# A change to a kernel

A Trainium2 kernel in raw Bass. Each change is traced through the code before it is run; then its result is given, and at the end why.

## The inputs

From the reference program:

~~~python
D_MODEL = 1024
BATCH = 1
SEQ = 1024
DEPTH = 1
HEAD_DIM = 64
GDN_HEADS = 6
GDN_DIM = GDN_HEADS * HEAD_DIM
GDN_CONV = 4
GDN_CHUNK = 64
NSA_HEADS = 6
NSA_KV_HEADS = 2
NSA_GROUP = NSA_HEADS // NSA_KV_HEADS
NSA_DIM = NSA_HEADS * HEAD_DIM
NSA_KV_DIM = NSA_KV_HEADS * HEAD_DIM
CMP_STRIDE = 16
CMP_LEN = 2 * CMP_STRIDE
SEL_BLOCK = 64
SEL_TOPK = 8
WINDOW = 512
Q_BLOCK = 128
CONV_CH = 256
CONV_WIDTH = 31
MIX_DIM = GDN_DIM + NSA_DIM + CONV_CH
D_FF = 2816
FFN_CONV = 3
ROPE_THETA = 10000.0
EPS = 1e-6
NEG = -1e30
FORCE = 1e4
SPLIT_SIZES = (GDN_DIM, GDN_DIM, GDN_DIM, GDN_DIM, GDN_HEADS, GDN_HEADS,
               NSA_DIM, NSA_KV_DIM, NSA_KV_DIM, NSA_KV_DIM, NSA_KV_DIM, NSA_KV_DIM, NSA_KV_DIM,
               3 * NSA_HEADS, 2 * CONV_CH)
IN_DIM = sum(SPLIT_SIZES)
kernel_name = "hybrid_gdn_nsa_conformer_block"
_drawn_inputs = setup_inputs
def setup_inputs(seed: int = 0) -> dict:
    key = jax.random.key(seed)
    ks = jax.random.split(key, 26)
    f32 = jnp.float32
    nrm = lambda k, shape, sc: jax.random.normal(k, shape, f32) * sc
    gain = lambda k, n: 1.0 + 0.05 * jax.random.normal(k, (DEPTH, n), f32)
    dt = jnp.exp(jax.random.uniform(ks[10], (DEPTH, GDN_HEADS), f32, math.log(1e-3), math.log(1e-1)))
    return {
        "x": jax.random.normal(ks[0], (BATCH, SEQ, D_MODEL), f32),
        "positions": (jnp.arange(SEQ, dtype=jnp.int32)[None, :]
                      + jax.random.randint(ks[1], (BATCH, 1), 0, SEQ, dtype=jnp.int32)),
        "norm_mix_pre": gain(ks[2], D_MODEL),
        "norm_mix_post": gain(ks[3], D_MODEL),
        "norm_ffn_pre": gain(ks[4], D_MODEL),
        "norm_ffn_post": gain(ks[5], D_MODEL),
        "w_in": nrm(ks[6], (DEPTH, D_MODEL, IN_DIM), D_MODEL ** -0.5),
        "w_out": nrm(ks[7], (DEPTH, MIX_DIM, D_MODEL), MIX_DIM ** -0.5),
        "gdn_conv_w": nrm(ks[8], (DEPTH, GDN_CONV, 3 * GDN_DIM), GDN_CONV ** -0.5),
        "gdn_a_log": jnp.log(jax.random.uniform(ks[9], (DEPTH, GDN_HEADS), f32, 1.0, 16.0)),
        "gdn_dt_bias": dt + jnp.log(-jnp.expm1(-dt)),
        "gdn_norm_g": gain(ks[11], HEAD_DIM),
        "nsa_cmp_wk": nrm(ks[12], (DEPTH, CMP_LEN, HEAD_DIM, HEAD_DIM), (CMP_LEN * HEAD_DIM) ** -0.5),
        "nsa_cmp_wv": nrm(ks[13], (DEPTH, CMP_LEN, HEAD_DIM, HEAD_DIM), (CMP_LEN * HEAD_DIM) ** -0.5),
        "nsa_cmp_pe_k": nrm(ks[14], (DEPTH, CMP_LEN, HEAD_DIM), 0.02),
        "nsa_cmp_pe_v": nrm(ks[15], (DEPTH, CMP_LEN, HEAD_DIM), 0.02),
        "cc_dw_w": nrm(ks[16], (DEPTH, CONV_WIDTH, CONV_CH), CONV_WIDTH ** -0.5),
        "cc_dw_b": nrm(ks[17], (DEPTH, CONV_CH), 0.02),
        "cc_ln_g": gain(ks[18], CONV_CH),
        "cc_ln_b": nrm(ks[19], (DEPTH, CONV_CH), 0.02),
        "ffn_w_up": nrm(ks[20], (DEPTH, D_MODEL, 2 * D_FF), D_MODEL ** -0.5),
        "ffn_conv_w": nrm(ks[21], (DEPTH, FFN_CONV, 2 * D_FF), FFN_CONV ** -0.5),
        "ffn_w_down": nrm(ks[22], (DEPTH, D_FF, D_MODEL), D_FF ** -0.5),
    }
def setup_inputs(seed=0):
    import zlib
    import numpy as np
    out = dict(_drawn_inputs(seed))
    spreads = {}
    factors = {'nsa_cmp_pe_k': 22.322, 'nsa_cmp_pe_v': 4.584, 'cc_dw_b': 3.027, 'cc_ln_b': 5.28}
    for name, (base, spread) in spreads.items():
        noise = np.random.default_rng([zlib.crc32(name.encode()), seed]).standard_normal(out[name].shape)
        drawn = base * np.exp(spread * noise) if base else spread * noise
        out[name] = __import__('jax').numpy.asarray(drawn.astype(out[name].dtype))
    for name, factor in factors.items():
        out[name] = (out[name] * factor).astype(out[name].dtype)
    return out
~~~

## The kernel

This version passes the check below. Parts that the changes do not touch are left out, as marked.

~~~python
import math
from contextlib import ExitStack
import numpy as np
import concourse.bass as bass
from concourse import mybir
F32 = mybir.dt.float32
BF16 = mybir.dt.bfloat16
I32 = mybir.dt.int32
F32R = mybir.dt.float32r
ACT = mybir.ActivationFunctionType
ALU = mybir.AluOpType
AX = mybir.AxisListType
P = 128
S = 1024
D = 1024
NT = S // P
KD = D // P
HD = 64
GH = 6
GDIM = GH * HD
CH = 64
NH = 6
KV = 2
# ... lines 24 to 33 left out
DFF = 2816
NF = DFF // P
# ... lines 36 to 61 left out
        self.arena = arena
    def view(self, at, shape, dtype=F32):
        words = int(np.prod(shape)) // (2 if dtype == BF16 else 1)
        v = self.arena[:, at:at + words]
        if dtype != F32:
            v = v.bitcast(dtype)
        if len(shape) > 1:
            names = " ".join(f"d{i}" for i in range(len(shape)))
            v = v.rearrange(f"p ({names}) -> p {names}", **{f"d{i}": n for i, n in enumerate(shape)})
        return v
# ... lines 72 to 78 left out
        self.sem, self.n = sem, 0
# ... lines 80 to 85 left out
SPLIT_W = 1.0 / 64
def inv_freq():
    return (1.0 / (np.float32(THETA) ** (np.arange(0, HD, 2, dtype=np.float32) / np.float32(HD)))).astype(np.float32)
PC_GMIX, PC_GFFN, PC_GCONV, PC_CCW, PC_CCB, PC_LNG, PC_LNB, PC_GNG = 0, 8, 16, 52, 114, 116, 118, 120
# ... lines 90 to 112 left out
    for t, kind, kv in GROUPS:
# ... lines 114 to 125 left out
    at, places, after = 0, [], []
# ... lines 127 to 161 left out
    "vccocwcccwcmpppmwwopp"
)
_next = {name: iter(steps) for name, steps in THREADS.items()}
# ... lines 165 to 170 stand in the diff
    "qkv_st": ("prow_in", 224),
    "qk_in0": ("pos_in", 64),
# ... lines 173 to 188 left out
    "up_hi": ("w_hi", 36),
    "up_tap": ("tm_act", 16),
    "up_silu": ("cu_out", 4),
# ... lines 192 to 198 stand in the diff
    "v_hn": ("v_hn", 0),
    "wo_lv": ("conv_done", 9),
    "wo_used": ("b_dm", 16),
    "up_c1": ("rot_mul", 16),
    "up_conv": ("up_conv", 0),
    "f_y": ("cc_ag", 8),
    "wo_lo": ("w_lo", 28),
    "x1": ("h_lo", 8),
# ... lines 207 to 213 stand in the diff
    "xr_in0": ("x_in0", 32),
    "xr_in1": ("x_in1", 32),
    "xr_in2": ("gmix_in", 16),
    "up_st0": ("x_in2", 32),
# ... lines 218 to 222 left out
    "dn_st3": ("w_st3", 64),
    "x1r0": ("x_in0", 80),
# ... lines 225 to 232 stand in the diff
        def sem(name):
            if name not in sem_names:
                sem_names[name] = ctx.enter_context(nc.semaphore(name))
            return sem_names[name]
        def late(name, value=0):
            early, base = LATE[name]
            return sem(early), base + value
        arena_at = -(-nc.sbuf_base // 32) * 32
        arena = ctx.enter_context(nc.sbuf_tensor("arena", [P, 53200], F32))
        R = Regions(arena)
# ... lines 243 to 245 left out
        def rounded(name, at, shape):
            return shaped(nc.alloc_sbuf_tensor_at(name, [P, math.prod(shape)], F32R, offset=arena_at + 4 * at), shape)
        def plain(name, at, shape):
            return shaped(nc.alloc_sbuf_tensor_at(name, [P, math.prod(shape)], F32, offset=arena_at + 4 * at), shape)
        psum = ctx.enter_context(nc.psum_tensor("psum", [P, 8, 512], F32))
# ... lines 251 to 444 left out
        wo_q = [rounded(f"wo_q{c}", w + 1024, [D]) for c, w in enumerate(wo_at)]
        wo_st = [R.view(w, [D]) for w in (48224, 49248)]
        x1 = [R.view(20480 + 1024 * c, [D]) for c in range(2)]
        xr = [R.view(w, [D]) for w in (22528, 23552, 28672)]
# ... lines 449 to 456 stand in the diff
        up_at = (*slot_at[:3], 8192, 12288)
        up_slot = lambda u: 3 + u if u < 2 else u % 3
        up_st = [R.view(w, [KD, P]) for w in up_at]
# ... lines 460 to 481 stand in the diff
        conf_ps = psum[:, 4:8, :].rearrange("p a b -> p (a b)")
        block = ctx.enter_context(nc.Block())
# ... lines 484 to 539 left out
        for t, kind, _ in GROUPS:
# ... lines 541 to 558 left out
            sp.wait_ge(sem("w_lo"), 26)
            compress_load(sp, "nsa_cmp_wk", wck, "wck_in")
            sp.wait_ge(*late("qkv_st", 16 * 9))
            sp.wait_ge(sem("w_lo"), len(PIECES))
# ... lines 563 to 716 left out
        def mixer_act(act):
            flat = lambda x: x.rearrange("p h d -> p (h d)")
            def I0():
# ... lines 720 to 722 left out
                for c in range(2):
                    for par, rows in enumerate((LO, HI)):
                        src = psum[rows, 2, 128 + 64 * c:176 + 64 * c].rearrange("p (t h e) -> p t h e", t=NT, e=2)[:, :, :, par]
# ... lines 726 to 746 left out
                act.wait_ge(sem("g_ss"), t + 1)
                act.activation(rs, ss, ACT.Ln, bias=eps_c).then_inc(sem("g_ln"), 1)
                act.wait_ge(sem("g_ln"), t + 1)
                act.activation(rs, rs, ACT.Exp, scale=-0.5).then_inc(sem("g_rs"), 1)
# ... lines 751 to 770 left out
                    act.wait_ge(sem("c_ss"), t)
# ... lines 772 to 776 left out
                act.wait_ge(sem("c_ss"), t + 1)
# ... lines 778 to 838 left out
        def mixer_dve(v):
# ... lines 840 to 859 left out
                v.tensor_reduce(ss, sq, AX.X, ALU.add).then_inc(sem("g_ss"), 1)
            def A1n(t):
                v.wait_ge(sem("g_rs"), t + 1)
# ... lines 863 to 912 left out
                v.tensor_reduce(ss2, sq2, AX.X, ALU.add).then_inc(sem("c_ss"), 1)
# ... lines 914 to 929 left out
            def Nc1(t):
                v.wait_ge(sem("n_cm"), t + 1)
                ps = heads(psum[:, 4, 0:GDIM])
# ... lines 933 to 998 left out
        def mixer_pe(pe):
# ... lines 1000 to 1065 left out
            def per_chunk(out, lhs, rhs, start=True):
                for h in range(GH):
                    for rows in (LO, HI):
                        ins = pe.matmul(out[rows, h * CH:(h + 1) * CH], lhs[rows, h], rhs[rows, h], start=start, stop=True,
                                        skip_group_check=True)
# ... lines 1071 to 1132 left out
            def B3(t, c):
# ... lines 1134 to 1136 left out
                for h in range(GH):
                    ins = pe.matmul(psum[O_AT[c], 2, h * CH:(h + 1) * CH], QTc[t % 2][rows, h], vn[rows, h], start=False, stop=True,
                                    skip_group_check=True)
# ... lines 1140 to 1152 left out
                pe.wait_ge(sem("q_lo"), t + 1)
# ... lines 1154 to 1320 left out
        def wout_act(act):
# ... lines 1322 to 1336 left out
            def H(t):
                act.wait_ge(*late("v_tp", t + 1))
# ... lines 1339 to 1343 left out
        def wout_dve(v):
            def W1(t):
# ... lines 1346 to 1348 left out
                if t >= 2:
                    v.wait_ge(sem(f"x1_st{t % 2}"), 16 * (t // 2))
# ... lines 1351 to 1360 left out
            def H(t):
                v.wait_ge(*late("v_hi", t + 1))
                v.scalar_tensor_tensor(out=h2_of(h2_q, t), in0=h2_of(h2_p, t), scalar=1.0 - 1.0 / SPLIT_W,
                                       in1=tq_ps(t), op0=ALU.mult, op1=ALU.add).then_inc(late("v_lo")[0], 1)
            wrun(dict(P=W1, N=WN, H=H, S=lambda t: mix_split_lo(v, t)))
        def up_products(pe, u, halves, ks=range(KD)):
            j, g = divmod(u, 2)
# ... lines 1368 to 1374 stand in the diff
            def turn(t):
                pe.wait_ge(*late("v_hn", t + 1))
                if t and t < NT - 1:
                    pe.wait_ge(*late("v_lo", t))
                for k in range(KD):
                    ins = pe.transpose(tq_ps(t)[:, k // HT, k % HT], hn2[t % 3][:, k * P:(k + 1) * P], ident)
                ins.then_inc(late("v_tp")[0], 1)
            def up_begin(u, ks=range(KD)):
                if ks[0] == 0:
                    if u == 0:
                        pe.wait_ge(*late("v_lo", HT))
                    pe.wait_ge(*late("up_lo", u + 1))
# ... lines 1387 to 1410 left out
            up_begin(2, range(HT, KD))
        NU = 2 * NF
        def up_load(sp, u):
# ... lines 1414 to 1423 stand in the diff
                act.wait_ge(*late("up_mm", u - 2))
            act.activation(up_p[up_slot(u)], up_st[up_slot(u)], ACT.Copy, scale=1.0 - SPLIT_W).then_inc(late("up_hi")[0], 1)
        def up_split_lo(pool, u):
            pool.wait_ge(*late("up_hi", u + 1))
            pool.tensor_tensor(up_q[up_slot(u)], up_st[up_slot(u)], up_p[up_slot(u)], ALU.subtract).then_inc(late("up_lo")[0], 1)
        def tap(n, u):
# ... lines 1430 to 1490 stand in the diff
            if k == NF - 1:
                act.wait_ge(*late("dn_t", HT * m + HT))
            else:
                act.wait_ge(*late("dn_mm", (NF - 1) * m + k + 1))
        def dn_split_hi(act, kk):
# ... lines 1496 to 1518 stand in the diff
            v.scalar_tensor_tensor(out=ap_q[kk % 4], in0=ap_p[kk % 4], scalar=1.0 - 1.0 / SPLIT_W, in1=act_rows(kk),
                                   op0=ALU.mult, op1=ALU.add).then_inc(late("ap_lo")[0], 1)
        def down_load(sp, kk):
# ... lines 1522 to 1533 stand in the diff
            def stores(m):
                for t in range(HT * m, HT * m + HT):
                    for c in range(2 if t == NT - 1 else 1):
# ... lines 1537 to 1546 stand in the diff
                if kk == NF + 11:
                    stores(0)
                if kk == NF + 15:
                    sp.wait_ge(sem("stored"), 16 * HT)
# ... lines 1551 to 1553 left out
        def down_act(act):
            act.preload_act_table_set("natural_log_exp_and_others")
            def norm(t):
                act.wait_ge(*late("dn_t", t + 1))
                act.activation(junk2, dn_ps[t % HT], ACT.Square, accum_out=wss[:, t:t + 1]).then_inc(late("f_sq")[0], 1)
                act.wait_ge(*late("f_sq", t + 1))
                act.activation(wrs[:, t:t + 1], wss[:, t:t + 1], ACT.Ln, bias=eps_w, scale=1.0 / D).then_inc(late("f_ln")[0], 1)
                act.wait_ge(*late("f_ln", t + 1))
                act.activation(wrs[:, t:t + 1], wrs[:, t:t + 1], ACT.Exp, scale=-0.5).then_inc(late("f_rs")[0], 1)
# ... lines 1563 to 1570 left out
        def down_dve(v):
            def finish(t):
# ... lines 1573 to 1575 left out
                if t >= HT:
                    v.wait_ge(sem("fin_v"), t - HT + 1)
# ... lines 1578 to 1605 left out
        def down_pe(pe):
# ... lines 1607 to 1619 left out
            for m in range(2):
                k0 = NF * m
                tiles = range(HT * m, HT * m + HT)
                for part in (tiles[:HT - 1], tiles[HT - 1:]):
                    for k in range(2):
                        ready(k0 + k)
# ... lines 1626 to 1633 stand in the diff
                own_k = 4 if m else 2
                for k in range(2, NF - own_k):
                    ready(k0 + k)
# ... lines 1637 to 1646 left out
        def piece_load(sp, n):
            kind, c = PIECES[n]
            st, _ = piece(n)
            if 3 <= n < 22:
                sp.wait_ge(sem("w_lo"), n - 2)
            elif n == 23:
                sp.wait_ge(sem("w_lo"), 23)
            elif n == 24:
                sp.wait_ge(sem("w_lo"), 24)
# ... lines 1656 to 1659 left out
            elif n == 27:
                sp.wait_ge(sem("w_lo"), 25)
# ... lines 1662 to 1665 left out
                    sp.wait_ge(sem("w_hi"), n)
# ... lines 1667 to 1687 left out
                    act.wait_ge(sem("w_lo"), 22)
# ... lines 1689 to 1696 left out
            act.activation(p, st, ACT.Copy, scale=1.0 - SPLIT_W).then_inc(sem("w_hi"), 1)
        def split_lo(pool, n):
            st, (p, q) = piece(n)
            pool.wait_ge(sem("w_hi"), n + 1)
            pool.tensor_tensor(q, st, p, ALU.subtract).then_inc(sem("w_lo"), 1)
# ... lines 1702 to 1710 left out
        def silu(act, c):
            act.wait_ge(sem("conv_done"), c + 1)
            act.activation(y_qkv[c % 3], y_qkv[c % 3], ACT.Silu).then_inc(sem("qkv_ready"), 1)
            if c:
                qkv_store(act, c - 1)
# ... lines 1716 to 1718 left out
        def k_hi(act, t):
# ... lines 1720 to 1723 left out
                .then_inc(sem("k_hi"), 1)
        def k_lo(v, t):
            v.wait_ge(sem("k_hi"), t + 1)
            v.scalar_tensor_tensor(out=ks[t % 2][:, :, 1], in0=ks[t % 2][:, :, 0], scalar=1.0 - 1.0 / SPLIT_W,
                                   in1=kr[t % 2].rearrange("p w (k d) -> p (w k) d", k=KV), op0=ALU.mult, op1=ALU.add)\
                .then_inc(sem("k_lo"), 1)
        def q_hi(act, t):
            act.wait_ge(sem("rot"), 2 * NT + 2 * t + 2)
            act.activation(qs[t][:, :, 0], qtmp[t % 2], ACT.Copy, scale=1.0 - SPLIT_W).then_inc(sem("q_hi"), 1)
        def q_lo(pool, t):
            pool.wait_ge(sem("q_hi"), t + 1)
            pool.tensor_tensor(qs[t][:, :, 1], qtmp[t % 2], qs[t][:, :, 0], ALU.subtract).then_inc(sem("q_lo"), 1)
# ... lines 1736 to 1751 left out
            pe.wait_ge(sem("k_lo"), t + 1)
# ... lines 1753 to 1819 left out
                    pool.wait_ge(sem("w_lo"), AFTER_CM[i][-1] + 1)
# ... lines 1821 to 1825 left out
                    pool.wait_ge(sem("k_lo"), t - 1)
# ... lines 1827 to 1839 left out
                    pool.wait_ge(sem("q_lo"), t - 1)
# ... lines 1841 to 1855 left out
        def _(act):
# ... lines 1857 to 1876 left out
            for i in range(U_KC):
                ps = cm_ps[i % 2]
# ... lines 1879 to 1884 left out
                elif i < U_Z:
# ... lines 1886 to 1889 left out
                    act.activation(y_qkv[c % 3], ps, ACT.Copy,
                                   scale=pcol[:, PC_GCONV + 27 + c:PC_GCONV + 28 + c]).then_inc(sem("tap0"), 1)
# ... lines 1892 to 1899 left out
            for t in range(NT):
                act.wait_ge(sem("tm_done"), t + 1)
                act.activation(val[:, t], tm_bank("KV", t).rearrange("p (w c) -> p w c", w=4)[:, 1:4:2, :], ACT.Copy,
                               scale=1.0 / SPLIT_W).then_inc(sem("tm_act"), 1)
# ... lines 1904 to 1909 left out
            for t in range(NT):
                act.wait_ge(sem("tm_done"), NT + t + 1)
                ps = tm_bank("Q", t)
# ... lines 1913 to 1942 left out
        def _(v):
# ... lines 1944 to 2004 left out
            for i in range(U_KC):
# ... lines 2006 to 2009 left out
                elif U_CONV <= i < U_Z:
                    c = i - U_CONV
                    y, ps = y_qkv[c % 3], cm_ps[i % 2]
# ... lines 2013 to 2021 left out
                            ins.then_inc(sem("conv_done"), 1)
# ... lines 2023 to 2029 left out
            for n in range(2 * NT):
                b, t = divmod(n, NT)
                s = t % 2
                ps = tm_bank(("KV", "Q")[b], t)
# ... lines 2034 to 2037 left out
                    v.wait_ge(sem("k_lo"), NT)
# ... lines 2039 to 2087 left out
        def _(pe):
# ... lines 2089 to 2091 left out
                pe.wait_ge(sem("w_lo"), PIECES.index((kind, c)) + 1)
# ... lines 2093 to 2095 left out
                    pe.wait_ge(sem("conv_done") if i - 2 < U_Z else sem("z_out"), i - 1 - (U_CONV if i - 2 < U_Z else U_Z))
# ... lines 2097 to 2128 left out
            for n, (name, t) in enumerate(TM_STEPS):
# ... lines 2130 to 2136 left out
                for k in range(KD):
                    if t == 0 and k % 2 == 0:
                        pe.wait_ge(sem("w_lo"), 1 + max(PIECES.index((name.lower(), c)) for c in range(k // 2 + 1)))
# ... lines 2140 to 2154 left out
def kernel(**inputs):
# ... lines 2156 to 2159 left out
    for name in INPUTS:
        v = np.ascontiguousarray(inputs[name])
        arrays["in_" + name] = v
        a[name] = nc.dram_tensor("in_" + name, v.shape, mybir.dt.from_np(v.dtype), kind="ExternalInput").ap()
    inv = inv_freq().reshape(1, HD // 2)
    arrays["inv_freq"] = inv
    a["inv"] = nc.dram_tensor("inv_freq", inv.shape, F32, kind="ExternalInput").ap()
# ... lines 2167 to 2172 stand in the diff
~~~

## The check

Each version is built for the chip and then run in the instruction-level simulator with its race detector on. The run must end, and the outputs must be finite and agree with the reference within bounds. A version can fail by a data race, a semaphore race, a deadlock, NaN or inf, wrong values, a read of memory that it has not written, or a refusal by the build. The simulator fills memory that was never written with NaN and refuses most reads of bytes that still belong to an earlier tile.

## Change 1, to the kernel above

~~~diff
--- before.py
+++ after.py
@@ -165,6 +165,12 @@
 MIX = [next(_next[name]) for name in ORDER]
 assert not any(list(left) for left in _next.values())
 HT = NT // 2
+CLASSIC = 3
+MULTS = [(1, CLASSIC)]
+for _j in range(CLASSIC, NF):
+    MULTS += [(i, _j) for i in (5, 6, 2, 7)] + [(1, _j + 1)] * (_j + 1 < NF) + [(i, _j) for i in (4, 3)]
+PRODUCTS = len(MULTS)
+RING = 5
 LATE = {
     "n_cv": ("prow_zeroed", 1),
     "n_ou": ("pos_zeroed", 1),
@@ -192,7 +198,7 @@
     "f_sq": ("ssq", 24),
     "f_ln": ("rms", 16),
     "f_rs": ("tap0", 17),
-    "dn_hi": ("w_hi", 80),
+    "dn_hi": ("w_hi", 36 + 2 * CLASSIC + PRODUCTS),
     "ap_hi": ("rope_tab", 2),
     "ap_lo": ("rot", 40),
     "w_y": ("h_scaled", 8),
@@ -207,7 +213,7 @@
     "v_lo": ("rot", 32),
     "up_lo": ("w_lo", 33),
     "up_prod": ("ident_ready", 2),
-    "dn_lo": ("w_lo", 77),
+    "dn_lo": ("w_lo", 33 + 2 * CLASSIC + PRODUCTS),
     "fin": ("h_lo", 16),
     "wo_st0": ("w_st0", 160),
     "wo_st1": ("w_st1", 112),
@@ -225,8 +231,19 @@
     "x1r1": ("x_in1", 80),
     "x1r2": ("gpost_in", 32),
     "x1r3": ("gp_in", 32),
+    "sw_st0": ("x_in2", 64),
+    "sw_st1": ("x_in3", 64),
+    "t_f": ("k_lo", 8),
+    "t_pool": ("q_lo", 8),
+    "t_hi": ("k_hi", 8),
+    "t_lo": ("q_hi", 8),
+    "s_add": ("g_ss", 8),
+    "c_cp": ("g_rs", 8),
+    "c_add": ("c_ss", 8),
+    "act_st0": ("wck_in", 32),
+    "act_st1": ("wcv_in", 32),
 }
-def build(nc, a, out, scratch, qkv_mid):
+def build(nc, a, out, scratch, qkv_mid, act_mid):
     ctx = ExitStack()
     with ctx:
         sem_names = {}
@@ -449,8 +466,8 @@
         hn2 = xr
         gpost_mix = R.view(32768, [D])
         gffn = R.view(33792, [D])
-        h2_p = rounded("h2_p", 34816, [KD, S])
-        h2_q = rounded("h2_q", 43008, [KD, S])
+        h2_p = rounded("h2_p", 34816, [2, KD, S // 2])
+        h2_q = rounded("h2_q", 43008, [2, KD, S // 2])
         wss, wrs = stat_a[:, 0:2 * NT], stat_b[:, 0:2 * NT]
         act_f = [R.view(w, [S]) for w in [*range(0, 15360, S), *range(20480, 28672, S)]][:NF]
         slot_at = (28672, 31744, 15360, 34816)
@@ -460,22 +477,44 @@
         up_p = [rounded(f"up_p{c}", w + 1024, [KD, P]) for c, w in enumerate(up_at)]
         up_q = [rounded(f"up_q{c}", w + 2048, [KD, P]) for c, w in enumerate(up_at)]
         y_up = [R.view(18432 + 1024 * c, [S]) for c in range(2)]
-        dn_slot = (2, 0, 1, 3)
+        dn_slot = (0, 1, 3, 2)
         dn_st = [R.view(slot_at[c], [D]) for c in dn_slot]
         dn_p = [rounded(f"dn_p{c}", slot_at[c] + 1024, [D]) for c in dn_slot]
         dn_q = [rounded(f"dn_q{c}", slot_at[c] + 2048, [D]) for c in dn_slot]
-        ap_at = (52176, 27648, 37888, 38912)
+        ap_at = (52176, 39936, 37888, 38912)
         ap_p = [rounded(f"ap_p{c}", w, [HT * P]) for c, w in enumerate(ap_at)]
         ap_q = [rounded(f"ap_q{c}", w + HT * P, [HT * P]) for c, w in enumerate(ap_at)]
         gpost_ffn = R.view(40960, [D])
         y_dn = R.view(43008, [NT, D])
         x1r = lambda t: y_dn[:, (t + HT) % NT]
-        junk2 = R.view(39936, [D])
+        junk2 = R.view(41984, [D])
         dn_ps = [psum[:, 2 * c:2 * c + 2, :].rearrange("p a b -> p (a b)") for c in range(HT)]
         tq_ps = lambda t: (psum[:, 6:8, :] if t < NT - 1 else psum[:, 1:4:2, :]).rearrange("p a (k c) -> p a k c", c=P)
-        h2_of = lambda h, t: h[:, :, t * P:(t + 1) * P].rearrange("p (a k) c -> p a k c", a=2)
+        h2_of = lambda h, t: h[:, t // HT, :, t % HT * P:(t % HT + 1) * P].rearrange("p (a k) c -> p a k c", a=2)
         wm_ps = [psum[:, 2 * c:2 * c + 2, :].rearrange("p a b -> p (a b)") for c in range(3)]
         up_ps = [psum[:, 4 * c:4 * c + 4, :].rearrange("p (g a) b -> p g (a b)", g=2) for c in range(2)]
+        HALF = S // 2
+        x_quad = lambda h, kh, th: h[:, th, HT * kh:HT * kh + HT]
+        t_at = {5: 3072, 6: 7168, 7: 11264}
+        t_p = {i: rounded(f"t_p{i}", w, [HT, HALF]) for i, w in t_at.items()}
+        t_q = {i: rounded(f"t_q{i}", w + 2048, [HT, HALF]) for i, w in t_at.items()}
+        t_f = {i: R.view(w, [HT, HALF]) for i, w in ((5, 20480), (7, 22528), (6, 24576), (4, 26624))}
+        x_at = {1: (0, 0), 2: (1, 0), 3: (1, 1), 4: (0, 1)}
+        x_p = {**t_p, **{i: x_quad(h2_p, *q) for i, q in x_at.items()}}
+        x_q = {**t_q, **{i: x_quad(h2_q, *q) for i, q in x_at.items()}}
+        sw = [R.view(w, [2, KD, P]) for w in (28672, 20480)]
+        s_e1 = [R.view(w, [HT, P]) for w in (30720, 22528)]
+        s_e2 = [R.view(w, [HT, P]) for w in (31232, 23040)]
+        w_of = lambda j, g, kh: sw[j % 2][:, g, HT * kh:HT * kh + HT]
+        slab_at = (23552, 24576, 25600, 31744, 32768)
+        slab_p = [rounded(f"slab_p{n}", w, [HT, P]) for n, w in enumerate(slab_at)]
+        slab_q = [rounded(f"slab_q{n}", w + 512, [HT, P]) for n, w in enumerate(slab_at)]
+        c_a = [R.view(w, [S]) for w in (15360, 19456)]
+        c_b = [R.view(w, [S]) for w in (33792, 18432)]
+        y_a = [R.view(w, [S]) for w in (16384, 27648)]
+        y_b = [R.view(w, [S]) for w in (17408, 26624)]
+        mult_ps = lambda i, j: psum[:, 4 * (j % 2) + {1: 0, 6: 0, 7: 0, 4: 0, 2: 1, 5: 2, 3: 2}[i], :]
+        left, right = slice(0, HALF), slice(HALF, S)
         cm_ps = [psum[:, 2 * s:2 * s + 2, :].rearrange("p a b -> p (a b)") for s in range(2)]
         x_ps = [psum[:, 4 + 2 * s:6 + 2 * s, :].rearrange("p a b -> p (a b)") for s in range(2)]
         glu = x_ps
@@ -1368,7 +1407,7 @@
             for k in ks:
                 for w, x in ((up_p[up_slot(u)], h2_p), (up_q[up_slot(u)], h2_q)):
                     for h in halves:
-                        ins = pe.matmul(up_ps[j % 2][:, g, h * 512:(h + 1) * 512], w[:, k], x[:, k, h * 512:(h + 1) * 512],
+                        ins = pe.matmul(up_ps[j % 2][:, g, h * 512:(h + 1) * 512], w[:, k], x[:, h, k],
                                         start=k == 0 and x is h2_p, stop=True, skip_group_check=True)
             return ins
         def wout_pe(pe):
@@ -1414,10 +1453,62 @@
             j, g = divmod(u, 2)
             sp.dma_start(up_st[up_slot(u)], a["ffn_w_up"][0].rearrange("(k p) n -> p k n", p=P)[:, :, j * P + g * DFF:(j + 1) * P + g * DFF])\
                 .then_inc(late(f"up_st{u % 3}")[0], 16)
+        def mult_at(i, j):
+            return MULTS.index((i, j))
+        def mult_done(eng, i, j):
+            eng.wait_ge(*late("up_mm", 2 * CLASSIC + mult_at(i, j) + 1))
+        def part_done(eng, i, j):
+            eng.wait_ge(*late("up_lo", 2 * CLASSIC + mult_at(i, j) + 1))
+        CONV_B, CONV_A = 1, 2
+        def conv_done(eng, j, which):
+            eng.wait_ge(*late("up_conv", 2 * j + which))
+        S_ADDS = (5, 6, 7, 3)
+        def sum_done(eng, i, j):
+            eng.wait_ge(*late("s_add", len(S_ADDS) * (j - CLASSIC) + S_ADDS.index(i) + 1))
+        C_COPIES = [(1, CLASSIC)]
+        for j_ in range(CLASSIC, NF):
+            C_COPIES += [(6, j_), (7, j_)] + [(1, j_ + 1)] * (j_ + 1 < NF) + [(4, j_)]
+        def copy_done(eng, i, j):
+            eng.wait_ge(*late("c_cp", C_COPIES.index((i, j)) + 1))
+        C_ADDS = [x for j_ in range(CLASSIC, NF) for x in ([(3, j_ - 1)] * (j_ > CLASSIC) + [(2, j_), (5, j_)])] + [(3, NF - 1)]
+        def add_done(eng, i, j):
+            eng.wait_ge(*late("c_add", C_ADDS.index((i, j)) + 1))
+        def sum_source(i, j):
+            return {1: w_of(j, 0, 0), 2: w_of(j, 0, 1), 3: s_e1[j % 2], 4: w_of(j, 1, 1), 5: s_e1[j % 2], 6: s_e2[j % 2], 7: w_of(j, 1, 0)}[i]
+        def pair_landed(eng, j):
+            eng.wait_ge(*late(f"sw_st{j % 2}", 32 * ((j - CLASSIC) // 2 + 1)))
+        def pair_load(sp, j):
+            for g in range(2):
+                sp.dma_start(sw[j % 2][:, g], a["ffn_w_up"][0].rearrange("(k p) n -> p k n", p=P)[:, :, j * P + g * DFF:(j + 1) * P + g * DFF])\
+                    .then_inc(late(f"sw_st{j % 2}")[0], 16)
+        def spill(sp, j):
+            sp.wait_ge(*late("up_prod", j + 1))
+            sp.dma_start(act_mid[j], y_b[j % 2]).then_inc(late(f"act_st{j % 2}")[0], 16)
+        def spilled(eng, j):
+            eng.wait_ge(*late(f"act_st{j % 2}", 16 * len([x for x in range(CLASSIC, j + 1) if x % 2 == j % 2])))
         def up_loads(sp):
-            for u in range(3, NU):
+            for u in range(3, 2 * CLASSIC):
                 sp.wait_ge(*late("up_lo", u - 2))
                 up_load(sp, u)
+            sp.wait_ge(*late("t_lo", 2))
+            pair_load(sp, CLASSIC)
+            sp.wait_ge(*late("up_mm", 4))
+            pair_load(sp, CLASSIC + 1)
+            for j in range(CLASSIC, NF):
+                if j + 2 < NF:
+                    part_done(sp, 4, j)
+                    sum_done(sp, 3, j)
+                    pair_load(sp, j + 2)
+                elif j == NF - 2:
+                    part_done(sp, 3, j)
+                    down_load(sp, 0)
+                else:
+                    mult_done(sp, 1, j)
+                    down_load(sp, 2)
+                    mult_done(sp, 6, j)
+                    down_load(sp, 1)
+                if j > CLASSIC:
+                    spill(sp, j - 1)
         def up_split_hi(act, u):
             act.wait_ge(*late(f"up_st{u % 3}", 16 * (u // 3 + 1)))
             if u >= 3:
@@ -1430,61 +1521,294 @@
             j, g = divmod(u, 2)
             col = PC_FCONV + (2 * n + g) * NF + j
             return pcol[:, col:col + 1]
-        def up_y(u):
-            j, g = divmod(u, 2)
-            return act_f[j] if g else y_up[j % 2]
+        def split_mult_hi(act, i, j):
+            n = mult_at(i, j)
+            if n >= RING:
+                act.wait_ge(*late("up_mm", 2 * CLASSIC + n - RING + 1))
+            elif n == 0:
+                act.wait_ge(*late("t_lo", 2))
+            elif n < 3:
+                act.wait_ge(*late("t_lo", 3))
+            else:
+                act.wait_ge(*late("up_mm", 2 * CLASSIC - 1))
+            if i in S_ADDS:
+                sum_done(act, i, j)
+            else:
+                pair_landed(act, j)
+            act.activation(slab_p[n % RING], sum_source(i, j), ACT.Copy, scale=1.0 - SPLIT_W).then_inc(late("up_hi")[0], 1)
+        def split_mult_lo(pool, i, j):
+            n = mult_at(i, j)
+            pool.wait_ge(*late("up_hi", 2 * CLASSIC + n + 1))
+            pool.tensor_tensor(slab_q[n % RING], sum_source(i, j), slab_p[n % RING], ALU.subtract).then_inc(late("up_lo")[0], 1)
         def up_act(act):
             for s in range(2):
                 act.wait_ge(sem(f"x1_st{s}"), 16 * NT // 2)
-            for u in range(NU):
+            def classic_tap(u):
                 j, g = divmod(u, 2)
                 act.wait_ge(*late("up_mm", u + 1))
                 if g == 0 and j >= 2:
                     act.wait_ge(*late("up_prod", j - 1))
-                act.activation(up_y(u), up_ps[j % 2][:, g], ACT.Copy, scale=tap(2, u)).then_inc(late("up_tap")[0], 1)
-                if u + 3 < NU:
-                    up_split_hi(act, u + 3)
+                act.activation(act_f[j] if g else y_up[j % 2], up_ps[j % 2][:, g], ACT.Copy, scale=tap(2, u)).then_inc(late("up_tap")[0], 1)
+            def t_hi(i, n, made, count):
+                act.wait_ge(*late(made, count))
+                if i == 6:
+                    act.wait_ge(*late("up_mm", 1))
+                if i == 7:
+                    act.wait_ge(*late("up_mm", 2))
+                if i == 4:
+                    act.wait_ge(*late("up_mm", 2 * CLASSIC))
+                act.activation(x_p[i], t_f[i], ACT.Copy, scale=SPLIT_W).then_inc(late("t_hi")[0], 1)
+            def silu(j):
+                if j < CLASSIC:
+                    act.wait_ge(*late("up_conv", 2 * j + 1))
+                    y = y_up[j % 2]
                 else:
-                    dn_split_hi(act, u + 3 - NU)
-                if u == NU - 3:
+                    conv_done(act, j, CONV_A)
+                    y = y_a[j % 2]
+                act.activation(y, y, ACT.Silu).then_inc(late("up_silu")[0], 1)
+            def copied(i, j):
+                mult_done(act, i, j)
+                dst = {1: c_a[j % 2][:, left], 6: c_a[j % 2][:, right], 7: c_b[j % 2][:, right], 4: c_b[j % 2][:, left]}[i]
+                if i == 1 and j >= CLASSIC + 2:
+                    conv_done(act, j - 2, CONV_A)
+                if i == 1 and j == CLASSIC:
+                    act.wait_ge(*late("up_prod", 2))
+                if i == 7 and j >= CLASSIC + 2:
+                    conv_done(act, j - 2, CONV_B)
+                if i == 7 and j == CLASSIC:
+                    act.wait_ge(*late("up_prod", 3))
+                act.activation(dst, mult_ps(i, j), ACT.Copy).then_inc(late("c_cp")[0], 1)
+            def tap_b(j):
+                add_done(act, 5, j)
+                copy_done(act, 4, j)
+                if j >= CLASSIC + 2:
+                    spilled(act, j - 2)
+                act.activation(y_b[j % 2], c_b[j % 2], ACT.Copy, scale=tap(2, 2 * j + 1)).then_inc(late("up_tap")[0], 1)
+            def tap_a(j):
+                add_done(act, 3, j)
+                add_done(act, 2, j)
+                if j >= CLASSIC + 2:
+                    act.wait_ge(*late("up_prod", j - 1))
+                act.activation(y_a[j % 2], c_a[j % 2], ACT.Copy, scale=tap(2, 2 * j)).then_inc(late("up_tap")[0], 1)
+            t_hi(5, 0, "t_f", 3)
+            classic_tap(0)
+            up_split_hi(act, 3)
+            classic_tap(1)
+            up_split_hi(act, 4)
+            silu(0)
+            t_hi(7, 1, "t_pool", 1)
+            classic_tap(2)
+            up_split_hi(act, 5)
+            t_hi(6, 2, "t_f", 6)
+            classic_tap(3)
+            silu(1)
+            split_mult_hi(act, *MULTS[0])
+            classic_tap(4)
+            split_mult_hi(act, *MULTS[1])
+            split_mult_hi(act, *MULTS[2])
+            split_mult_hi(act, *MULTS[3])
+            classic_tap(5)
+            split_mult_hi(act, *MULTS[4])
+            copied(1, CLASSIC)
+            t_hi(4, 3, "t_pool", 2)
+            for j in range(CLASSIC, NF):
+                more = j + 1 < NF
+                if j > CLASSIC:
+                    tap_b(j - 1)
+                if more:
+                    split_mult_hi(act, 1, j + 1)
+                if j > CLASSIC:
+                    tap_a(j - 1)
+                else:
+                    silu(CLASSIC - 1)
+                split_mult_hi(act, 4, j)
+                copied(6, j)
+                split_mult_hi(act, 3, j)
+                if more:
+                    split_mult_hi(act, 5, j + 1)
+                else:
+                    dn_split_hi(act, 0)
                     act_split_hi(act, 0)
+                copied(7, j)
+                if j > CLASSIC:
+                    silu(j - 1)
+                if more:
+                    split_mult_hi(act, 6, j + 1)
+                    copied(1, j + 1)
+                    split_mult_hi(act, 2, j + 1)
+                copied(4, j)
+                if more:
+                    split_mult_hi(act, 7, j + 1)
+                else:
+                    dn_split_hi(act, 1)
                     act_split_hi(act, 1)
-                if u == NU - 1:
-                    act_split_hi(act, 2)
-                if g:
-                    act.wait_ge(*late("up_conv", u))
-                    act.activation(y_up[j % 2], y_up[j % 2], ACT.Silu).then_inc(late("up_silu")[0], 1)
+            tap_b(NF - 1)
+            dn_split_hi(act, 2)
+            act_split_hi(act, 2)
+            tap_a(NF - 1)
+            silu(NF - 1)
         def up_pool(pool):
-            for u in range(NU):
+            def prod(j):
+                pool.wait_ge(*late("up_silu", j + 1))
+                pool.wait_ge(*late("up_conv", 2 * j + 2))
+                x, y = (y_up[j % 2], act_f[j]) if j < CLASSIC else (y_a[j % 2], y_b[j % 2])
+                pool.tensor_tensor(y, x, y, ALU.mult).then_inc(late("up_prod")[0], 1)
+            up_split_lo(pool, 3)
+            pool.wait_ge(*late("t_f", 4))
+            pool.tensor_tensor(t_f[7], t_f[6], t_f[7], ALU.subtract).then_inc(late("t_pool")[0], 1)
+            up_split_lo(pool, 4)
+            prod(0)
+            up_split_lo(pool, 5)
+            pool.wait_ge(*late("t_f", 6))
+            pool.tensor_tensor(t_f[4], t_f[4], t_f[6], ALU.subtract).then_inc(late("t_pool")[0], 1)
+            prod(1)
+            for n in range(RING):
+                split_mult_lo(pool, *MULTS[n])
+            for j in range(CLASSIC, NF):
+                more = j + 1 < NF
+                if more:
+                    split_mult_lo(pool, 1, j + 1)
+                if j == CLASSIC:
+                    prod(CLASSIC - 1)
+                split_mult_lo(pool, 4, j)
+                split_mult_lo(pool, 3, j)
+                if more:
+                    split_mult_lo(pool, 5, j + 1)
+                else:
+                    dn_split_lo(pool, 0)
+                if j > CLASSIC:
+                    prod(j - 1)
+                if more:
+                    for i in (6, 2, 7):
+                        split_mult_lo(pool, i, j + 1)
+            dn_split_lo(pool, 1)
+            dn_split_lo(pool, 2)
+            prod(NF - 1)
+        def up_dve(v):
+            def classic_conv(u):
                 j, g = divmod(u, 2)
-                if u + 3 < NU:
-                    up_split_lo(pool, u + 3)
+                ps, y = up_ps[j % 2][:, g], act_f[j] if g else y_up[j % 2]
+                conv(ps, y, u, u + 1)
+            def conv(c, y, u, count):
+                v.wait_ge(*late("up_tap", count))
+                v.scalar_tensor_tensor(out=y[:, 1:S], in0=c[:, 0:S - 1], scalar=tap(1, u), in1=y[:, 1:S],
+                                       op0=ALU.mult, op1=ALU.add).then_inc(late("up_c1")[0], 1)
+                v.wait_ge(*late("up_c1", count))
+                v.scalar_tensor_tensor(out=y[:, 2:S], in0=c[:, 0:S - 2], scalar=tap(0, u), in1=y[:, 2:S],
+                                       op0=ALU.mult, op1=ALU.add).then_inc(late("up_conv")[0], 1)
+            def conv_b(j):
+                conv(c_b[j % 2], y_b[j % 2], 2 * j + 1, 2 * j + CONV_B)
+            def conv_a(j):
+                conv(c_a[j % 2], y_a[j % 2], 2 * j, 2 * j + CONV_A)
+            def whole(i):
+                v.scalar_tensor_tensor(out=t_f[i], in0=x_quad(h2_p, *T_FROM[i]), scalar=1.0 / SPLIT_W - 1.0, in1=x_quad(h2_q, *T_FROM[i]),
+                                       op0=ALU.mult, op1=ALU.add).then_inc(late("t_f")[0], 1)
+            T_FROM = {5: (0, 0), 7: (0, 1), 6: (1, 1), 4: (1, 0)}
+            def t_lo(i, n):
+                v.wait_ge(*late("t_hi", n + 1))
+                v.scalar_tensor_tensor(out=x_q[i], in0=x_p[i], scalar=1.0 - 1.0 / SPLIT_W, in1=t_f[i], op0=ALU.mult, op1=ALU.add)\
+                    .then_inc(late("t_lo")[0], 1)
+            def weight_sum(i, j):
+                if i == 5:
+                    pair_landed(v, j)
+                    if j >= CLASSIC + 2:
+                        part_done(v, 3, j - 2)
+                    out, x, y, op = s_e1[j % 2], w_of(j, 1, 0), w_of(j, 1, 1), ALU.add
+                elif i == 6:
+                    sum_done(v, 5, j)
+                    out, x, y, op = s_e2[j % 2], s_e1[j % 2], w_of(j, 0, 0), ALU.subtract
+                elif i == 7:
+                    sum_done(v, 5, j)
+                    out, x, y, op = w_of(j, 1, 0), w_of(j, 0, 0), w_of(j, 1, 0), ALU.subtract
                 else:
-                    dn_split_lo(pool, u + 3 - NU)
-                if g:
-                    pool.wait_ge(*late("up_silu", j + 1))
-                    pool.wait_ge(*late("up_conv", u + 1))
-                    pool.tensor_tensor(act_f[j], y_up[j % 2], act_f[j], ALU.mult).then_inc(late("up_prod")[0], 1)
-        def up_dve(v):
-            for u in range(NU):
-                j, g = divmod(u, 2)
-                ps, y = up_ps[j % 2][:, g], up_y(u)
-                v.wait_ge(*late("up_tap", u + 1))
-                v.scalar_tensor_tensor(out=y[:, 1:S], in0=ps[:, 0:S - 1], scalar=tap(1, u), in1=y[:, 1:S],
-                                       op0=ALU.mult, op1=ALU.add).then_inc(late("up_c1")[0], 1)
-                v.wait_ge(*late("up_c1", u + 1))
-                v.scalar_tensor_tensor(out=y[:, 2:S], in0=ps[:, 0:S - 2], scalar=tap(0, u), in1=y[:, 2:S],
-                                       op0=ALU.mult, op1=ALU.add).then_inc(late("up_conv")[0], 1)
-                if u == NU - 2:
+                    sum_done(v, 6, j)
+                    part_done(v, 5, j)
+                    out, x, y, op = s_e1[j % 2], w_of(j, 0, 1), s_e2[j % 2], ALU.subtract
+                v.tensor_tensor(out, x, y, op).then_inc(late("s_add")[0], 1)
+            def added(i, j):
+                mult_done(v, i, j)
+                src, dst = {2: (1, c_a[j % 2][:, left]), 5: (7, c_b[j % 2][:, right]), 3: (6, c_a[j % 2][:, right])}[i]
+                copy_done(v, src, j)
+                v.tensor_tensor(dst, dst, mult_ps(i, j), ALU.add).then_inc(late("c_add")[0], 1)
+            v.wait_ge(*late("wo_mm", NT))
+            v.wait_ge(*late("v_tp", NT))
+            for s in range(2):
+                v.wait_ge(sem(f"x1_st{s}"), 16 * NT // 2)
+            v.wait_ge(*late("v_lo", NT))
+            whole(5)
+            whole(7)
+            v.wait_ge(*late("t_f", 2))
+            v.tensor_tensor(t_f[5], t_f[7], t_f[5], ALU.subtract).then_inc(late("t_f")[0], 1)
+            classic_conv(0)
+            whole(6)
+            t_lo(5, 0)
+            classic_conv(1)
+            whole(4)
+            v.wait_ge(*late("t_pool", 1))
+            v.tensor_tensor(t_f[6], t_f[6], t_f[5], ALU.subtract).then_inc(late("t_f")[0], 1)
+            t_lo(7, 1)
+            classic_conv(2)
+            t_lo(6, 2)
+            classic_conv(3)
+            for i in (5, 6, 7):
+                weight_sum(i, CLASSIC)
+            classic_conv(4)
+            weight_sum(3, CLASSIC)
+            classic_conv(5)
+            t_lo(4, 3)
+            for j in range(CLASSIC, NF):
+                more = j + 1 < NF
+                if j > CLASSIC:
+                    added(3, j - 1)
+                if more:
+                    weight_sum(5, j + 1)
+                if j > CLASSIC:
+                    conv_b(j - 1)
+                    conv_a(j - 1)
+                added(2, j)
+                if more:
+                    weight_sum(6, j + 1)
+                else:
                     act_split_lo(v, 0)
-                    act_split_lo(v, 1)
+                added(5, j)
+                if more:
+                    weight_sum(7, j + 1)
+                    weight_sum(3, j + 1)
+            act_split_lo(v, 1)
+            added(3, NF - 1)
+            conv_b(NF - 1)
+            conv_a(NF - 1)
         def up_pe(pe):
             pe.wait_ge(*late("v_lo", NT))
-            for u in range(NU):
+            for u in range(2 * CLASSIC):
                 pe.wait_ge(*late("up_lo", u + 1))
                 if u >= 4:
                     pe.wait_ge(*late("up_conv", u - 3))
                 up_products(pe, u, (1,) if u < 3 else (0, 1)).then_inc(late("up_mm")[0], 1)
+            for n, (i, j) in enumerate(MULTS):
+                pe.wait_ge(*late("up_lo", 2 * CLASSIC + n + 1))
+                if i == 1 and j < CLASSIC + 2:
+                    pe.wait_ge(*late("up_conv", 2 * j - 2))
+                elif i == 1:
+                    copy_done(pe, 4, j - 2)
+                elif i == 2 and j >= CLASSIC + 2:
+                    add_done(pe, 2, j - 2)
+                elif i == 5:
+                    if j >= CLASSIC + 2:
+                        add_done(pe, 3, j - 2)
+                    pe.wait_ge(*late("t_lo", 3))
+                elif i in (6, 7):
+                    copy_done(pe, {6: 1, 7: 6}[i], j)
+                elif i == 4:
+                    copy_done(pe, 7, j)
+                    pe.wait_ge(*late("t_lo", 4))
+                elif i == 3:
+                    add_done(pe, 5, j)
+                for k in range(HT):
+                    for w, x in ((slab_p[n % RING], x_p[i]), (slab_q[n % RING], x_q[i])):
+                        ins = pe.matmul(mult_ps(i, j), w[:, k], x[:, k], start=k == 0 and x is x_p[i] and i not in (6, 7, 3, 4),
+                                        stop=True, skip_group_check=True)
+                ins.then_inc(late("up_mm")[0], 1)
         DN = 2 * NF
         def dn_used(act, kk):
             m, k = divmod(kk, NF)
@@ -1496,23 +1820,43 @@
             act.wait_ge(*late(f"dn_st{kk % 4}", 16 * (kk // 4 + 1)))
             if kk >= 4:
                 dn_used(act, kk - 4)
-            else:
-                act.wait_ge(*late("up_mm", min(NU - 2 + kk, NU)))
+            elif kk == 1:
+                mult_done(act, 2, NF - 1)
             act.activation(dn_p[kk % 4], dn_st[kk % 4], ACT.Copy, scale=1.0 - SPLIT_W).then_inc(late("dn_hi")[0], 1)
         def dn_split_lo(eng, kk):
             eng.wait_ge(*late("dn_hi", kk + 1))
+            if kk == 1:
+                conv_done(eng, NF - 2, CONV_B)
+            elif kk == 2:
+                mult_done(eng, 2, NF - 1)
+            elif kk == 3:
+                spilled(eng, NF - 2)
             eng.tensor_tensor(dn_q[kk % 4], dn_st[kk % 4], dn_p[kk % 4], ALU.subtract).then_inc(late("dn_lo")[0] if kk < 3 else sem("dn_lv"), 1)
         def dn_ready(eng, kk):
             eng.wait_ge(*late("dn_lo", kk + 1)) if kk < 3 else eng.wait_ge(sem("dn_lv"), kk - 2)
         def act_rows(kk):
             m, k = divmod(kk, NF)
             return act_f[k][:, HT * P * m:HT * P * (m + 1)]
+        RELOADS = [NF * m + k for m in range(2) for k in range(CLASSIC, NF - 1)]
+        def act_landed(eng, kk):
+            n = RELOADS.index(kk)
+            eng.wait_ge(sem(f"act_ld{n % 4}"), 16 * (n // 4 + 1))
+        def act_reload(sp, kk):
+            m, k = divmod(kk, NF)
+            n = RELOADS.index(kk)
+            if n >= 4:
+                act_landed(sp, RELOADS[n - 4])
+            sp.dma_start(act_rows(kk), act_mid[k][:, HT * P * m:HT * P * (m + 1)]).then_inc(sem(f"act_ld{n % 4}"), 16)
         def act_split_hi(act, kk):
             act.wait_ge(*late("up_prod", min(kk, NF - 1) + 1))
+            if CLASSIC <= kk % NF < NF - 1:
+                act_landed(act, kk)
             if kk >= 4:
                 dn_used(act, kk - 4)
-            elif kk >= 2:
-                act.wait_ge(*late("up_mm", NU))
+            elif kk == 2:
+                mult_done(act, 2, NF - 1)
+            elif kk:
+                mult_done(act, 4, NF - 1)
             act.activation(ap_p[kk % 4], act_rows(kk), ACT.Copy, scale=SPLIT_W).then_inc(late("ap_hi")[0], 1)
         def act_split_lo(v, kk):
             v.wait_ge(*late("ap_hi", kk + 1))
@@ -1522,12 +1866,13 @@
             k = kk % NF
             sp.dma_start(dn_st[kk % 4], a["ffn_w_down"][0, k * P:(k + 1) * P, :]).then_inc(late(f"dn_st{kk % 4}")[0], 16)
         def down_loads(sp):
-            for kk in range(3):
-                sp.wait_ge(*late("up_lo", NU - 2 + kk))
-                down_load(sp, kk)
-            for s in range(2):
-                sp.wait_ge(sem(f"x1_st{s}"), 16 * NT // 2)
-            sp.wait_ge(*late("up_mm", NU))
+            conv_done(sp, NF - 2, CONV_A)
+            down_load(sp, 3)
+            for j in range(CLASSIC, NF - 1):
+                spilled(sp, j)
+            sp.wait_ge(*late("up_mm", 2 * CLASSIC + PRODUCTS))
+            for kk in RELOADS[:3]:
+                act_reload(sp, kk)
             def x1_loads(m):
                 for t in range(HT):
                     sp.dma_start(x1r(HT * m + t), scratch[(HT * m + t) * P:(HT * m + t + 1) * P, :]).then_inc(late(f"x1r{t}")[0], 16)
@@ -1537,10 +1882,11 @@
                         sp.wait_ge(sem("fin_v"), t + 1 + c)
                         cols = slice(c * D // 2, (c + 1) * D // 2) if t == NT - 1 else slice(0, D)
                         sp.dma_start(out[0, t * P:(t + 1) * P, cols], y_dn[:, t, cols]).then_inc(sem("stored"), 16)
-            for kk in range(3, DN):
-                if kk >= 4:
-                    dn_ready(sp, kk - 4)
+            for kk in range(4, DN):
+                dn_ready(sp, kk - 4)
                 down_load(sp, kk)
+                if kk + 2 in RELOADS:
+                    act_reload(sp, kk + 2)
                 if kk == 8:
                     sp.dma_start(gpost_ffn, a["norm_ffn_post"][0].partition_broadcast(P)).then_inc(sem("gpost2_in"), 16)
                     x1_loads(0)
@@ -1626,8 +1972,13 @@
                         for t in part:
                             if k == 0 and m:
                                 pe.wait_ge(*late("f_y", t - HT + 1))
-                            elif k == 0:
-                                pe.wait_ge(*late("up_conv", NU - HT + 1 + t))
+                            elif k == 0 and t == 1:
+                                add_done(pe, 3, NF - 2)
+                            elif k == 0 and t == 2:
+                                copy_done(pe, 4, NF - 1)
+                                add_done(pe, 2, NF - 1)
+                            elif k == 0 and t == HT - 1:
+                                add_done(pe, 3, NF - 1)
                             ins = pair(k0 + k, t, k == 0, False)
                         if part[-1] == tiles[-1]:
                             ins.then_inc(late("dn_mm")[0], 1)
@@ -2167,6 +2518,7 @@
     out = nc.dram_tensor("out_0", (1, S, D), F32, kind="ExternalOutput").ap()
     scratch = nc.dram_tensor("x_mid", (S, D), F32, kind="Internal").ap()
     qkv_mid = nc.dram_tensor("qkv_mid", (9, P, S), F32, kind="Internal").ap()
-    build(nc, a, out, scratch, qkv_mid)
+    act_mid = nc.dram_tensor("act_mid", (NF, P, S), F32, kind="Internal").ap()
+    build(nc, a, out, scratch, qkv_mid, act_mid)
     r = run_bass_kernel_spmd(nc, [arrays], core_ids=[0])
     return r.results[0]["out_0"]
~~~

### Trace

1. The diff, in order.
   - Constants: `CLASSIC = 3`, `MULTS`, `PRODUCTS`, `RING = 5`.
   - LATE: new bases for `dn_hi` and `dn_lo`; new names `sw_st*`, `t_f`, `t_pool`, `t_hi`, `t_lo`, `s_add`, `c_cp`, `c_add`, `act_st*`.
   - `h2_p`/`h2_q` become `[2, KD, S // 2]`, with `h2_of` and `x[:, h, k]` following. `dn_slot`, `ap_at` and `junk2` move.
   - New SBUF views: `t_p`, `t_q`, `t_f`, `sw`, `s_e1`, `s_e2`, slabs, `c_a`, `c_b`, `y_a`, `y_b`. New PSUM map `mult_ps`.
   - `up_loads`, `up_act`, `up_pool`, `up_dve` and `up_pe` are rewritten for seven products per channel pair.
   - The down phase gains reloads from the DRAM tensor `act_mid`, new slot waits and new PSUM waits.

2. Does the algebra hold? S1 = `w(1,0)+w(1,1)`, S2 = S1−`w(0,0)`, S3 = `w(0,0)-w(1,0)`, S4 = `w(0,1)`−S2. T1 = X01−X00, T2 = X11−T1, T3 = X11−X01, and T4 is X10−T2, the negated form. Bank 0 collects P1, +P6, +P7, +P4 and is copied at each stage. Bank 2 holds P5, then P5+P3. Then `c_a` left = P1+P2, `c_a` right = P1+P6+P5+P3, `c_b` right = P1+P6+P7+P5, `c_b` left = P1+P6+P7+P4. With T4 negated, the plus is right. The values agree.

3. Is the scale right? `whole` forms 63·p + q, the full value. `t_hi` writes p = t/64 and `t_lo` writes t − 63p, the same form as h2. Products remain at 1/64, as in the classic path.

4. Counts. j = 3..21 is 19 pairs, so 133 products. `up_hi` runs over 6 + 133, giving `dn_hi` 36 + 139 = 175 and `dn_lo` 33 + 139 = 172, as the formulas say. The order of `MULTS` is n=0 (1,3), 1 (5,3), 2 (6,3), 3 (2,3), 4 (7,3), 5 (1,4), 6 (4,3), 7 (3,3), 8 (5,4). Scalar and Pool split in exactly that order. `up_st0` carries u=0 and u=3, 32 increments from base 32, matching `sw_st0` at 64. The base of `up_mm` is in lines left out.

5. Old slots against the T operands. u=0 sits at 8192..11264 and u=1 at 12288..15360. `t_hi(6)` writes from 7168 after `up_mm` 1, and `t_hi(7)` writes from 11264 after `up_mm` 2. `t_hi(4)` overwrites quad (0,1) of `h2_p`, which the classic products read; `act.wait_ge(*late("up_mm", 2 * CLASSIC))` closes it.

6. Chain of the `t_f` buffers. The `t_f` increments are whole5=1, whole7=2, T1=3, whole6=4, whole4=5, T2=6. Pool forms T3 in `t_f[7]` after `t_f` 4, and the Vector write of T2 into `t_f[6]` waits `t_pool` 1, so Pool's first read of `t_f[6]` is safe. Pool's second use is `pool.tensor_tensor(t_f[4], t_f[4], t_f[6], ALU.subtract)` after `t_f` 6. It reads `t_f[6]`, words 24576..26624, and signals `t_pool` 2.

7. Who reuses `t_f[6]`? `slab_at` puts slab 1 at 24576 and slab 2 at 25600, both inside it. `split_mult_hi` for n=1 and n=2 waits `act.wait_ge(*late("t_lo", 3))`, which is Vector's `t_lo(6, 2)`. That covers the Vector and Scalar reads of T2. Does it cover Pool's read in step 6? `t_lo(6, 2)` waits only `t_hi` 3, and `t_hi(6)` waits `t_f` 6 and `up_mm` 1. Neither comes after `t_pool` 2.

8. Could another wait before n=1 on Scalar supply that order? The Pool queue is `up_split_lo(3)`, T3, `up_split_lo(4)`, `prod(0)`, `up_split_lo(5)`, T4 subtraction, `prod(1)`, mult splits. Proof would need `up_prod` 2, `t_pool` 2 or `up_lo` 7 on some path.
   - `classic_tap(4)` waits `up_mm` 5 and, with j=2, `up_prod` 1. That is `prod(0)`, before the subtraction.
   - `up_mm` 5 is PE's u=4, which waits `up_lo` 5 (`up_split_lo(4)`) and `up_conv` 1. Both stop earlier in Pool's queue.
   - `silu(1)` waits `up_conv` 3, from Vector's `classic_conv(2)`, which waits taps and its own `up_c1`.
   - `split_mult_hi(1, 3)` waits `t_lo` 2 and `pair_landed(3)`. SP issued that load after `t_lo` 2.
   - n=1 is (5,3), so it waits `sum_done(5, 3)`. Vector issues that sum after `classic_conv(3)`, whose inputs are `up_tap` 4 and `up_c1` 4, and after `pair_landed(3)`. The `part_done` inside it applies only for j ≥ 5.
   
   The first waits past the subtraction are `classic_tap(5)`'s successors: `copied(1, CLASSIC)` with `up_mm` 7 and `up_prod` 2, and `t_hi(4)` with `t_pool` 2. Both come after n=1 and n=2 on Scalar. Thus Scalar's write of `slab_p[1]` (24576..25088), and of `slab_p[2]` (25600..26112), has no order against Pool's read of `t_f[6]`. Engines have separate streams and synchronize only through semaphores, as the Trainium skill's "Trainium Architecture — The Big Picture" states.

9. Is the pair perhaps tied by data? Pool's `up_split_lo(5)` needs `up_hi` 6, given before `t_hi(6)`. Nothing returns from Pool to Scalar. A slow Pool (two-input work) could still be reading T2 while slab 1 is written. Luck of timing may keep values right, but no line orders them.

10. Slabs 0, 3 and 4. Slab 0 at 23552 lies in `t_f[7]`; its last readers are `t_hi(7)` and `t_lo(7)`, closed by `t_lo` 2, and Pool's T3 is behind `t_pool` 1. Slabs 3 and 4 lie in u=4's slot, 31744..34816, and wait `up_mm` 5. Later trips wait for the product five back: n=5 waits `up_mm` 7, and n=132 waits `up_mm` 134.

11. PSUM. (1,3) writes bank 4 after `up_conv` 4; (1,4) writes bank 0 after `up_conv` 6. (6,j) waits for copy 1, (7,j) for copy 6, (4,j) for copy 7, and (3,j) for add 5. For j ≥ 5, bank 0/4 restarts after copy (4,j−2), bank 1/5 after add (2,j−2), and bank 2/6 after add (3,j−2). Ordered.

12. Channel buffers. `c_a[1]` at 19456 is the old `y_up[1]`, guarded by `up_prod` 2; `c_b[1]` at 18432 is `y_up[0]`, guarded by `up_prod` 3. `y_b` reuse waits `spilled(j-2)` and `y_a` reuse waits `up_prod` j−1. At j=21, `y_b[1]` at 26624 equals `act_f[21]`, so the missing spill of j=21 is intended. `s_e1` reuse waits `part_done(3, j - 2)`.

13. Deadlock at the start? `t_hi(7)` needs T3, which needs `whole(6)` after `classic_conv(0)`, and `classic_tap(0)` is already issued. `weight_sum(3, 3)` needs `up_lo` 8, which needs the split of n=1, issued after `classic_tap(4)`. Vector has run `classic_conv(4)` by then. No cycle appears.

14. Weighing. Algebra, counts, ring and PSUM order hold. An unguarded pair is Pool's subtraction reading `t_f[6]` against Scalar's splits into slabs 1 and 2, where `t_lo` 3 stands in for a wait that would also need Pool's `t_pool` 2. It occurs once, early in the up phase, ahead of any down-phase question. The race detector is expected to report it as a data race, even though usual timing favours Pool finishing first.

Verdict before the run: it fails with a data race (chance of passing: 17 in 100).

### Result

The version failed with a data race.

~~~text
RaceCondition: Single-core race (core 0)
WRITE(slab_p1_167) without proper synchronization with prior op READ(arena) which is Pool instruction #319, but this WRITE is only synchronized with Pool instructions through #317.
Prior Instruction I-1252 :  PL TensorTensor wait:S[k_lo]>=14 out=[dt.float32@arena_set+26624:[[53200, 128], [1, 2048]]] in=[dt.float32@arena_set+26624:[[53200, 128], [1, 2048]], dt.float32@arena_set+24576:[[53200, 128], [1, 2048]]] op=AluOpType.subtract  update:S[q_lo]++1
Current Instruction I-3157 : ACT Activation wait:S[g_ss]>=9 out=[dt.float32r@slab_p1_167_set:[[512, 128], [1, 512]]] in=[dt.float32@arena_set+22528:[[53200, 128], [1, 512]], 0, 0.984375, 0] func=ActivationFunctionType.Copy  update:S[w_hi]++1
~~~

## Trying a fix

Steps 7 and 8 found this: `k_lo` 14 is `t_f` 6 and `q_lo` is `t_pool`, so Pool #319 is the T4 subtraction; `g_ss` 9 is `sum_done(5, 3)` before slab 1's write. The `n < 3` branch, covering slabs 1 and 2, must also wait for `t_pool` 2.

~~~diff
--- before.py
+++ after.py
@@ -1530,4 +1530,5 @@
             elif n < 3:
                 act.wait_ge(*late("t_lo", 3))
+                act.wait_ge(*late("t_pool", 2))
             else:
                 act.wait_ge(*late("up_mm", 2 * CLASSIC - 1))
~~~

The added wait puts Pool's last read of `t_f[6]` before both slab writes. Pool reaches that subtraction on `up_silu` 1, `up_conv` 2, `up_hi` 6 and `t_f` 6, all reachable without the split of n=1, so no cycle forms. No semaphore count changes. The main risk is a second race or a value error hidden until now in the long tail of slot handovers or in the left-out lines; the printed handovers appear ordered. Chance of passing: 76 in 100.

The patched version passed the check.

The run confirms that the version passes with Pool's read ordered before the slab writes; no chip ran the patched version. The patch cures the fault: Scalar's split of n = 1, and all that follows it on Scalar, now waits until Pool's subtraction is done, while n = 0 is not held by it. "must also wait" is too strong: `t_lo(6, 2)` could wait for `t_pool` 2 instead and carry the order. For n = 2 the wait adds nothing, since n = 1 stands before it on Scalar.

## Why change 1 failed

A wait on one reader of a buffer gives no order against another engine that reads it independently; every reader has to be covered before the bytes are reused. Before the change, the printed up phase gave these words to `act_f[19]` and `act_f[20]`, with no Pool temporary under a slab.

The architecture page says engines run in parallel and synchronize only through semaphores, so a chip could build T4 from overwritten T2. How often is not run.

The trace in hindsight. The forecast was right, and steps 7 and 8 decided it. Step 9's "Nothing returns from Pool to Scalar" is too broad: `classic_tap(4)` waits `up_prod` 1, but that lies before the subtraction. Recounted: 19 pairs and 133 products, bases 175 and 172, `up_lo` 8 for `part_done(5, 3)`, waits `up_mm` 7 and 134 for n = 5 and 132. The remark that usual timing favours Pool was a guess, not run. The patched version's pass bears out, for the checker, what the trace held about PSUM order, the start-up cycle and the algebra.

To carry over. When a new buffer is laid over a temporary that more than one engine reads, list every reader and find for each an order before the write: for example a wait of its own, a chain of waits, such a wait earlier in the queue of the writing engine, or, for a reader on the writing engine itself, an explicit drain. A completion by one reader's engine says nothing of a reader on another engine, unless a wait stands between them, even where both started from the same semaphore value.
